# A change to a kernel

A Trainium2 kernel in raw Bass. Each change is traced through the code before it is run; then its result is given, and at the end why.

## The inputs

From the reference program:

~~~python
D_MODEL = 1024
BATCH = 1
SEQ = 256
DEPTH = 2
MLA_HEADS = 6
MLA_NOPE = 64
MLA_ROPE = 32
MLA_V = 64
MLA_Q_RANK = 256
MLA_KV_RANK = 128
MLA_WIDTH = MLA_HEADS * MLA_V
LRU_WIDTH = 384
LRU_BLOCKS = 6
LRU_BLOCK = LRU_WIDTH // LRU_BLOCKS
LRU_C = 8.0
CONV_WIDTH = 4
CONV_PAD = (1, 2)
SWA_Q_HEADS = 4
SWA_KV_HEADS = 2
SWA_HEAD_DIM = 64
SWA_WINDOW = 128
SWA_WIDTH = SWA_Q_HEADS * SWA_HEAD_DIM
MIX_WIDTH = MLA_WIDTH + LRU_WIDTH + SWA_WIDTH
BLOCK_Q = 128
ROPE_THETA = 10000.0
EPS = 1e-6
NEG_BIG = -1e30
IN_SPLITS = (MLA_Q_RANK, MLA_KV_RANK, MLA_ROPE,
             SWA_WIDTH, SWA_KV_HEADS * SWA_HEAD_DIM, SWA_KV_HEADS * SWA_HEAD_DIM,
             LRU_WIDTH, LRU_WIDTH)
IN_WIDTH = 1696
PEER_HEADS = 8
PEER_NKEYS = 128
PEER_EXPERTS = PEER_NKEYS * PEER_NKEYS
PEER_DKEY = 256
PEER_TOPK = 16
PEER_CHUNK = 128
kernel_name = 'hybrid_mla_rglru_swa_peer_encoder'
~~~

The reference program's inputs, by name, type and shape:

~~~text
x: float32 [1, 256, 1024]
positions: int32 [1, 256]
norm_mix: float32 [2, 1024]
w_in: float32 [2, 1024, 1696]
q_norm: float32 [2, 256]
w_uq: float32 [2, 256, 576]
kv_norm: float32 [2, 128]
w_ukv: float32 [2, 128, 768]
conv_w: float32 [2, 4, 384]
conv_b: float32 [2, 384]
lru_wa: float32 [2, 2, 6, 64, 64]
lru_ba: float32 [2, 2, 6, 64]
lru_wx: float32 [2, 2, 6, 64, 64]
lru_bx: float32 [2, 2, 6, 64]
lru_lambda: float32 [2, 2, 384]
swa_sink: float32 [2, 4]
grp_norm: float32 [2, 1024]
w_out: float32 [2, 1024, 1024]
norm_ffn: float32 [2, 1024]
peer_wq: float32 [2, 1024, 2048]
peer_subkeys: float32 [2, 2, 128, 128]
peer_u: float32 [2, 16384, 1024]
peer_v: float32 [2, 16384, 1024]
norm_final: float32 [1024]
~~~

## The kernel

This version passes the check below. Parts that the changes do not touch are left out, as marked.

~~~python
from contextlib import ExitStack
import numpy as np
import concourse.bass as bass
from concourse import mybir
EPS = 1e-6
NEG_BIG = -1e30
P = 128
D = 1024
DC = D // P
SEQ = 256
NT = SEQ // P
DEPTH = 2
H_MLA, NOPE, ROPE, V_MLA = 6, 64, 32, 64
QK = NOPE + ROPE
Q_RANK, KV_RANK = 256, 128
MLA_W = H_MLA * V_MLA
LRU_W = 384
LC = LRU_W // P
LRU_C = 8.0
HALO = 3
H_SWA, KV_SWA, HD = 4, 2, 64
SWA_W = H_SWA * HD
WINDOW = 128
IN_A = Q_RANK + KV_RANK + ROPE + SWA_W + 2 * KV_SWA * HD
IN_W = IN_A + 2 * LRU_W
SQ0 = Q_RANK + KV_RANK + ROPE
# ... lines 27 to 40 left out
I32 = mybir.dt.int32
# ... lines 42 to 45 left out
ROUND = 1.5 * 2.0 ** 23
TWO_PI_1, TWO_PI_2 = 6.28125, 0.00193500518798828125
TWO_PI_3 = 2 * np.pi - TWO_PI_1 - TWO_PI_2
PI_IN = 3.1415925
C_ID, C_IOTA, C_INV, C_MASK = 0, 128, 256, 304
C_EPS = C_MASK + NT * SEQ
C_W = C_EPS + 1
NF = HD // 2 + ROPE // 2
V_NMIX, V_NFFN, V_QN, V_KVN, V_GRP = 0, 8, 16, 18, 19
V_CW, V_CB, V_BA, V_BX, V_LAM, V_SINK = 27, 39, 42, 48, 54, 60
V_W = 64
def encoder(nc, x_in, pos_in, const_in, vec_in, w_in, w_uq, w_ukv, w_lru, w_out, w_q, sub_k,
            peer_u, peer_v, norm_f, x_spill, gates_dram, out):
    ctx = ExitStack()
    with ctx:
        def sem(name):
            return ctx.enter_context(nc.semaphore(name))
        base_byte = -(-nc.sbuf_base // 32) * 32
        ctx.enter_context(nc.sbuf_tensor("arena", [P, 53200], F32))
        def at(name, word, shape, dt=F32):
            return nc.alloc_sbuf_tensor_at(name, shape, dt, offset=base_byte + 4 * word)
        const = at("const", 0, [P, C_W])
        cos = at("cos", 824, [P, NT, NF])
        sin = at("sin", 920, [P, NT, NF])
        vec = at("vec", 1016, [P, V_W])
        skT = at("skT", 1080, [P, 2, NK])
        stat = at("stat", 1336, [P, 256])
        x = at("x", 1600, [P, NT, D])
        xT = at("xT", 3648, [P, DC, SEQ])
        mixT = at("mixT", 5696, [P, DC, SEQ])
        ARENA_A = 7744
        ARENA_B = ARENA_A + 32768
        win_a = at("win_a", ARENA_A, [P, DC, IN_A])
        win_b = at("win_b", ARENA_A + DC * IN_A, [P, DC, 2 * LRU_W])
        wq = at("wq", ARENA_A, [P, 2 * PH, DC, P])
        wout = at("wout", ARENA_A + 16384, [P, DC, D])
        wuq = at("wuq", ARENA_A + 24576, [P, 2, H_MLA * QK])
        wukv = at("wukv", ARENA_A + 25728, [P, H_MLA * (NOPE + V_MLA)])
        wlru = at("wlru", ARENA_A + 26496, [P, 12, P])
        xs = at("xs", ARENA_A + 28032, [P, NT, D])
        ropeA = at("ropeA", ARENA_A + 28032, [P, 384])
        ropeB = at("ropeB", ARENA_A + 28032 + 384, [P, 384])
        ones = at("ones", ARENA_A + 32384, [P, P])
        qb = at("qb", ARENA_A + 30080, [P, NT, H_MLA, QK])
# ... lines 90 to 94 left out
        xc = at("xc", ARENA_A + 784, [P, LC, SEQ])
        lr = at("lr", ARENA_A + 1552, [P, 2, LC, SEQ])
        li = at("li", ARENA_A + 3088, [P, 2, LC, SEQ])
        la = at("la", ARENA_A + 4624, [P, 2, LC, SEQ])
        lt = at("lt", ARENA_A + 6160, [P, 2, LC, SEQ])
        proj = at("proj", ARENA_B, [P, NT, IN_A])
        cT = at("cT", ARENA_B + 1856, [P, 3, SEQ])
        qkT = at("qkT", ARENA_B + 2624, [P, H_MLA, 2 * SEQ])
        vb = at("vb", ARENA_B + 5696, [P, NT, H_MLA, V_MLA])
        sT = at("sT", ARENA_B + 6464, [P, 6, SEQ])
# ... lines 105 to 110 left out
        x_back = at("x_back", ARENA_B, [P, NT, D])
# ... lines 112 to 129 left out
        x_lo = at("x_lo", 3648, [P, DC, SEQ], F32R)
        x_hi = at("x_hi", 5696, [P, DC, SEQ], F32R)
        bank = [ctx.enter_context(nc.psum_tensor(f"bank{b}", [P, 512], F32)) for b in range(8)]
# ... lines 133 to 144 stand in the diff
        s_nf, s_spill, s_back, s_out = sem("ld_nf"), sem("spilled"), sem("x_back"), sem("stored")
        ld_raw = [sem(f"ld_raw{s}") for s in range(RAWS)]
        zeroed, ones_ready = sem("zeroed"), sem("ones_ready")
        ang_ready, trig = sem("ang_ready"), sem("trig")
        x_ready, rms_ready, xs_ready, xT_ps, xT_ready = (
            sem(n) for n in ("x_ready", "rms_ready", "xs_ready", "xT_ps", "xT_ready"))
        proj_ps, proj_a, proj_d, lru_ps, lx_ready, lg_ready = (
            sem(n) for n in ("proj_ps", "proj_a", "proj_d", "lru_ps", "lx_ready", "lg_ready"))
        c_rms, cn_ready, cT_ps, cT_ready, q_ps, kv_ps, q_nope, q_rope, kv_a, k_rope, s_rope = (
# ... lines 154 to 167 stand in the diff
        xhi_ready, xlo_ready, one_eq, one_j_ready, one_i_ready, gate_ps, gate_ready = (
            sem(n) for n in ("xhi_ready", "xlo_ready", "one_eq", "one_j_ready", "one_i_ready", "gate_ps", "gate_ready"))
        hi_done, lo_done, blk_done, gelu_done, pf_done, p_hi, p_lo = (
            sem(n) for n in ("hi_done", "lo_done", "blk_done", "gelu_done", "pf_done", "p_hi", "p_lo"))
# ... lines 172 to 176 left out
        GB = GT // 2
        U_LOW = (HK - NG) // 4
        TURNS = HK // 4
        def lru_bank(j):
# ... lines 181 to 192 stand in the diff
                if lay == 0:
                    sp.dma_start(vec[:], vec_in[lay]).then_inc(s_vec, 16)
                    for c in range(DC):
                        sp.dma_start(win_a[:, c], w_in[lay, :, c * IN_A:(c + 1) * IN_A]).then_inc(s_win_a, 16)
                    sp.dma_start(win_b[:], w_in[lay, :, DC * IN_A:]).then_inc(s_win_b, 16)
                else:
                    sp.wait_ge(p_lo, halves(lay, 0) * HK // 2)
                sp.dma_start(wuq[:], w_uq[lay]).then_inc(s_wuq, 16)
                sp.dma_start(wukv[:], w_ukv[lay]).then_inc(s_wukv, 16)
                sp.wait_ge(zeroed, lay + 1)
                sp.dma_start(wlru[0:64, :, 0:64], w_lru[lay, 0:64]).then_inc(s_lru, 16)
                sp.dma_start(wlru[64:P, :, 64:P], w_lru[lay, 64:P]).then_inc(s_lru, 16)
                sp.dma_start(wout[:], w_out[lay]).then_inc(s_wout, 16)
                sp.dma_start(skT[:], sub_k[lay]).then_inc(s_sk, 16)
# ... lines 207 to 215 stand in the diff
                for half in range(2):
                    for table, run in ((peer_u, 0), (peer_v, HK)):
                        first = 1 if half == 0 and run == 0 else 0
# ... lines 219 to 244 left out
                        elif half and lay + 1 < DEPTH:
# ... lines 246 to 254 left out
                            sp.dma_start(win_b[:], w_in[lay + 1, :, DC * IN_A:]).then_inc(s_win_b, 16)
# ... lines 256 to 260 left out
                sp.dma_start(x_back[:], x_spill).then_inc(s_back, 16)
# ... lines 262 to 264 left out
            sp.dma_start(out, xs[:]).then_inc(s_out, 16)
            sp.wait_ge(s_out, 16)
        @block.tensor
        def _(pe):
# ... lines 269 to 281 stand in the diff
                pe.wait_ge(s_win_a, 16 * DC * (lay + 1))
                pe.wait_ge(xT_ready, 8 * (2 * lay + 1))
                HALF = IN_A // 2
                for n in range(NT):
                    for half in range(2):
                        for c in range(DC):
# ... lines 288 to 290 left out
                pe.wait_ge(s_win_b, 16 * (lay + 1))
# ... lines 292 to 303 left out
                pe.wait_ge(s_wuq, 16 * (lay + 1))
# ... lines 305 to 312 left out
                pe.wait_ge(lg_ready, 3 * (lay + 1))
                pe.wait_ge(s_wukv, 16 * (lay + 1))
                W3 = 3 * (NOPE + V_MLA)
                for n in range(NT):
# ... lines 317 to 322 stand in the diff
                pe.wait_ge(k_rope, 2 * (lay + 1))
                for h in range(H_MLA):
                    if h >= 4:
                        pe.wait_ge(qk_ready, H_MLA * lay + h - 3)
                    for w, src in enumerate((qb, kb)):
                        for n in range(NT):
# ... lines 329 to 351 stand in the diff
                        if h < H_MLA:
                            q_, k_ = qkT[0:QK, h, n * P:(n + 1) * P], qkT[0:QK, h, SEQ:]
                        else:
                            g = h - H_MLA
                            q_, k_ = sT[0:HD, g, n * P:(n + 1) * P], sT[0:HD, H_SWA + g // 2, :]
                        last = mm(bank[h % 2][:, n * SEQ:(n + 1) * SEQ], q_, k_, start=True, stop=True)
                    last.then_inc(sc_ps, 1)
                def transpose_p(h):
                    pe.wait_ge(p_ready, NH * lay + h + 1)
                    if h >= 2:
                        pe.wait_ge(pt_ready, NH * lay + h - 1)
# ... lines 363 to 367 left out
                def weigh_v(h):
                    pe.wait_ge(pt_ready, NH * lay + h + 1)
                    if h >= 2:
                        pe.wait_ge(o_done, NH * lay + h - 1)
                    for n in range(NT):
                        for kt in range(NT):
                            if h < H_MLA:
                                v_ = vb[:, kt, h, :]
                            else:
                                g = (h - H_MLA) // 2
                                v_ = proj[:, kt, SV0 + g * HD:SV0 + (g + 1) * HD]
                            last = mm(bank[6 + h % 2][:, n * HD:(n + 1) * HD],
                                      prT[:, h % 2, (kt * NT + n) * P:(kt * NT + n + 1) * P], v_,
                                      start=kt == 0, stop=kt == NT - 1)
                    last.then_inc(o_ps, 1)
                pe.wait_ge(qk_ready, H_MLA * (lay + 1))
                scores(0)
                for h in range(NH):
                    if h + 1 < NH:
                        scores(h + 1)
# ... lines 388 to 413 stand in the diff
                pe.wait_ge(s_sk, 16 * (lay + 1))
                pe.wait_ge(s_wq1, 16 * (lay + 1))
                def key_scores(i):
# ... lines 417 to 503 left out
                    for s in range(4):
                        v_block(s, V + HK - 4 + s, R + HK // 2 - 2 + s // 2, last_block=half == 1 and s == 3)
        @block.scalar
# ... lines 507 to 517 stand in the diff
                    for c in (2 * b, 2 * b + 1):
# ... lines 519 to 527 stand in the diff
                af(stat[:, 16:22], vec[:, V_LAM:V_LAM + 6], ACT.Abs)
# ... lines 529 to 534 stand in the diff
                    af(proj[:, 0, half * HALF:(half + 1) * HALF], bank[half][:, 0:HALF],
                       ACT.Copy).then_inc(proj_a, 1)
                act.wait_ge(proj_d, 2 * (lay + 1))
                act.drain()
                for w, (c0, c1) in enumerate(((0, Q_RANK), (Q_RANK, KR0))):
                    for n in range(NT):
                        af(xs[:, 0, 0:c1 - c0], proj[:, n, c0:c1], ACT.Square,
                           accum_out=stat[:, 4 + 2 * w + n:5 + 2 * w + n])
                        act.drain()
                af(stat[:, 8:10], stat[:, 4:6], ACT.Sqrt, bias=eps, scale=1.0 / Q_RANK)
                af(stat[:, 10:12], stat[:, 6:8], ACT.Sqrt, bias=eps, scale=1.0 / KV_RANK).then_inc(c_rms, 1)
# ... lines 546 to 550 left out
                for j in range(3):
                    g = V_QN + j if j < 2 else V_KVN
                    af(cT[:, j, :], bank[j // 2][:, (j % 2) * SEQ:(j % 2 + 1) * SEQ], ACT.Copy,
                       scale=vec[:, g:g + 1]).then_inc(cT_ready, 1)
                for n in range(NT):
                    for half in range(2):
                        act.wait_ge(q_ps, 4 * lay + 2 * n + half + 1)
                        b = bank[2 * n + half][:, 0:3 * QK].rearrange("p (h d) -> p h d", h=3)
                        af(qb[:, n, 3 * half:3 * half + 3, 0:NOPE], b[:, :, 0:NOPE], ACT.Copy).then_inc(q_nope, 1)
                for n in range(NT):
                    for half in range(2):
                        act.wait_ge(kv_ps, 4 * lay + 2 * n + half + 1)
# ... lines 563 to 585 stand in the diff
                    if h >= 2:
                        act.wait_ge(pt_ps, NH * lay + h - 1)
                    for n in range(NT):
                        src = bank[h % 2] if h < H_MLA else sw
                        last = af(pr[:, h % 2, n * SEQ:(n + 1) * SEQ], src[:, n * SEQ:(n + 1) * SEQ], ACT.Exp,
                                  bias=stat[:, 84 + 2 * h + n:85 + 2 * h + n],
                                  scale=QK ** -0.5 if h < H_MLA else 1.0,
                                  accum_out=stat[:, 104 + 2 * h + n:105 + 2 * h + n])
                        if h >= H_MLA:
                            g = V_SINK + h - H_MLA
# ... lines 596 to 618 stand in the diff
                    act.wait_ge(ld_raw[s], ld)
                    if type(q) is not int or q > 1:
                        act.wait_ge(blk_done, q - 1)
                    af(hl[s % 2][:, 0], raw[:, s], ACT.Copy).then_inc(hi_done, 1)
# ... lines 623 to 627 left out
                def activate(s, q, i):
                    act.wait_ge(blk_done, q + 1)
                    af(act_g[:, bass.ds(i * SEQ, SEQ)], bank[4 + s % 2][:, 0:SEQ], ACT.Gelu).then_inc(gelu_done, 1)
                def copy_gates(s, g, t0, stored):
                    for b in range(2):
# ... lines 633 to 635 left out
                        src = bank[6 + b][:].rearrange("p (t i) -> p t i", t=GB)
# ... lines 637 to 714 left out
            rms(2 * DEPTH)
        @block.vector
        def _(dve):
# ... lines 718 to 727 stand in the diff
                    dve.wait_ge(xT_ps, 4 * o_ + b + 1)
                    for c in (2 * b, 2 * b + 1):
                        ts(xT[:, c, :], bank[4 + b][:, (c % 2) * SEQ:(c % 2 + 1) * SEQ],
                           vec[:, gain + c:gain + c + 1], None, ALU.mult).then_inc(xT_ready, 1)
            def rotate(out1, out2, src, trig_n, heads, half):
                c0 = 0 if half == HD // 2 else HD // 2
                shape = [P, heads, 2, half]
                a = ropeA[:, 0:heads * 2 * half].rearrange("p (h w d) -> p h w d", h=heads, w=2)
                b = ropeB[:, 0:heads * 2 * half].rearrange("p (h w d) -> p h w d", h=heads, w=2)
                cs, sn = (t[:, trig_n, c0:c0 + half].unsqueeze(1).unsqueeze(1).broadcast_to(shape)
                          for t in (cos, sin))
                tt(a, src, cs, ALU.mult)
                tt(b, src, sn, ALU.mult)
                dve.drain()
                tt(out1, a[:, :, 0], b[:, :, 1], ALU.subtract)
# ... lines 743 to 772 stand in the diff
                u, z, z2, q, s8, n8 = (stat[:, 16 + 6 * k:22 + 6 * k] for k in (0, 3, 4, 5, 1, 2))
                ts(z, u, 2.0, None, ALU.add)
                dve.drain()
                v.reciprocal(z, z)
# ... lines 777 to 782 left out
                for k in range(8, 0, -1):
                    dve.drain()
                    stt(q, q, 1.0 / (2 * k + 1), z2, ALU.add, ALU.mult)
                ts(s8, vec[:, V_LAM:V_LAM + 6], -LRU_C, 0.0, ALU.mult, ALU.max)
                dve.drain()
                stt(q, q, 1.0, z, ALU.add, ALU.mult)
# ... lines 789 to 796 stand in the diff
                    cp(proj[:, 1, half * HALF:(half + 1) * HALF], bank[2 + half][:, 0:HALF]).then_inc(proj_d, 1)
                dve.wait_ge(lru_ps, 6 * (lay + 1))
                v.memset(lxp[:, :, 0:1], 0.0)
                v.memset(lxp[:, :, SEQ + 1:], 0.0)
                for c in range(LC):
                    cp(lxp[:, c, 1:SEQ + 1], lru_bank(c)).then_inc(lx_ready, 1)
# ... lines 803 to 811 left out
                dve.wait_ge(trig, 2)
                for n in range(NT):
                    src = proj[:, n, SQ0:SV0].rearrange("p (h w d) -> p h w d", h=6, w=2)
                    rotate(src[:, :, 0], src[:, :, 1], src, n, 6, HD // 2).then_inc(s_rope, 1)
                for n in range(NT):
                    src = proj[:, n, KR0:KR0 + ROPE].rearrange("p (h w d) -> p h w d", h=1, w=2)
# ... lines 818 to 831 stand in the diff
                        src = lxp[:, c, k:k + SEQ]
                        if k == 0:
                            last = ts(xc[:, c], src, w_, vec[:, V_CB + c:V_CB + c + 1], ALU.mult, ALU.add)
                        else:
                            last = stt(xc[:, c], src, w_, xc[:, c], ALU.mult, ALU.add)
# ... lines 837 to 845 stand in the diff
                    nm = stat[:, 84 + 2 * h:86 + 2 * h]
                    mx = stat[:, 64 + 2 * h:66 + 2 * h]
                    if h < H_MLA:
                        v.reduce_max(mx, bank[h % 2][:].rearrange("p (n k) -> p n k", n=NT), AX.X)
                        dve.drain()
                        ts(nm, mx, -QK ** -0.5, None, ALU.mult).then_inc(negm, 1)
                    else:
                        if h > H_MLA:
                            dve.wait_ge(p_ready, NH * lay + h)
# ... lines 855 to 860 left out
                def copy_pT(h):
# ... lines 862 to 864 left out
                    cp(prT[:, h % 2, :], bank[2 + h % 2][:]).then_inc(pt_ready, 1)
                def norm_o(h):
                    dve.wait_ge(o_ps, NH * lay + h + 1)
                    s_ = stat[:, 104 + 2 * h:106 + 2 * h]
# ... lines 869 to 873 left out
                    for n in range(NT):
                        last = ts(o[:, n, h * HD:(h + 1) * HD], bank[6 + h % 2][:, n * HD:(n + 1) * HD],
                                  stat[:, 104 + 2 * h + n:105 + 2 * h + n], None, ALU.mult)
                    last.then_inc(o_done, 1)
# ... lines 878 to 900 stand in the diff
                    dve.drain()
                    tt(f[0], f[0], lg[:].rearrange("p c t -> p (c t)"), ALU.mult)
                    dve.drain()
                    tt(lt[:, 0].rearrange("p c t -> p (c t)"), f[0], f[0], ALU.mult).then_inc(osq_ready, 1)
                row_max(0)
                for h in range(NH):
                    if h + 1 < NH:
                        row_max(h + 1)
# ... lines 909 to 936 stand in the diff
                for n in range(NT):
# ... lines 938 to 947 stand in the diff
                    dve.wait_ge(hi_done, q + 1)
                    tt(hl[s % 2][:, 1], raw[:, s], hl[s % 2][:, 0], ALU.subtract).then_inc(lo_done, 1)
                def top16(val, idx, src, work):
                    v.max(val[:, 0:8], src)
# ... lines 952 to 1106 left out
                        if s == 1:
                            split_p(1, R + HK // 2 - 1, HK - 2)
                dve.wait_ge(blk_done, q0(lay + 1, 0))
                dve.wait_ge(s_back, 16 * (lay + 1))
# ... lines 1111 to 1119 stand in the diff
            for n in range(NT):
                tt(xs[:, n, :], xs[:, n, :], norm_fb[:], ALU.mult).then_inc(final, 1)
        @block.gpsimd
        def _(pool):
            for lay in range(DEPTH):
                if lay:
# ... lines 1126 to 1131 stand in the diff
                    if i >= 2:
                        pool.wait_ge(top2, PH * lay + i - 1)
                    for a0, a1, nb, c0 in ((0, PA, TOP, 0), (PA, TOP, PB, PA * TOP)):
                        sh = [P, NT, a1 - a0, nb]
# ... lines 1136 to 1150 left out
def kernel(**inputs):
# ... lines 1152 to 1159 left out
    const = np.zeros((P, C_W), np.float32)
# ... lines 1161 to 1168 left out
    vec = np.concatenate(
# ... lines 1170 to 1197 left out
~~~

## The check

Each version is built for the chip and then run in the instruction-level simulator with its race detector on. The run must end, and the outputs must be finite and agree with the reference within bounds. A version can fail by a data race, a semaphore race, a deadlock, NaN or inf, wrong values, a read of memory that it has not written, or a refusal by the build. The simulator fills memory that was never written with NaN and refuses most reads of bytes that still belong to an earlier tile.

## Change 1, to the kernel above

~~~diff
--- before.py
+++ after.py
@@ -133,12 +133,12 @@
         ident = const[:, C_ID:C_ID + P]
         iota = const[:, C_IOTA:C_IOTA + NK]
         eps = const[:, C_EPS:C_EPS + 1]
-        ang = at("ang", ARENA_B, [P, 5, NT, NF])
-        posi = at("posi", ARENA_B + 600, [P, NT], I32)
-        posf = at("posf", ARENA_B + 608, [P, NT])
+        ang = at("ang", ARENA_B + 12096, [P, 5, NT, NF])
+        posi = at("posi", ARENA_B + 12576, [P, NT], I32)
+        posf = at("posf", ARENA_B + 12584, [P, NT])
         norm_fb = at("norm_fb", ARENA_A, [P, D])
-        s_const, s_pos, s_x, s_vec, s_win_a, s_win_b, s_wuq, s_wukv, s_lru, s_wout, s_wq1, s_wq0, s_sk = (
-            sem("ld_" + n) for n in ("const", "pos", "x", "vec", "win_a", "win_b", "wuq", "wukv", "lru",
+        s_const, s_pos, s_x0, s_x1, s_vec, s_win_a, s_win_b, s_wuq, s_wukv, s_lru, s_wout, s_wq1, s_wq0, s_sk = (
+            sem("ld_" + n) for n in ("const", "pos", "x0", "x1", "vec", "win_a", "win_b", "wuq", "wukv", "lru",
                                      "wout", "wq1", "wq0", "sk"))
         final = sem("final")
         gates_out, gates_back = [sem(f"gates_out{s}") for s in range(2)], sem("gates_back")
@@ -154,14 +154,14 @@
             sem(n) for n in ("c_rms", "cn_ready", "cT_ps", "cT_ready", "q_ps", "kv_ps", "q_nope", "q_rope",
                              "kv_a", "k_rope", "s_rope"))
         qk_ps, qk_ready, sT_ps, sT_ready = (sem(n) for n in ("qk_ps", "qk_ready", "sT_ps", "sT_ready"))
-        lam_u, lam_ready, xc_ready, gates_ps, gates_ready, a_ready, t_ready, bq_ready, b_root = (
+        lam_u, lam_ready, xc_ready, gates_ps, gates_ready, a_ready, ix_ready, aix_ready, b_root, b_ready = (
             sem(n) for n in ("lam_u", "lam_ready", "xc_ready", "gates_ps", "gates_ready", "a_ready",
-                             "t_ready", "bq_ready", "b_root"))
+                             "ix_ready", "aix_ready", "b_root", "b_ready"))
         osq_ready, osum_ps, orms = sem("osq_ready"), sem("osum_ps"), sem("orms")
         sc_ps, negm, p_ready, pt_ps, pt_ready, o_ps, o_done = (
             sem(n) for n in ("sc_ps", "negm", "p_ready", "pt_ps", "pt_ready", "o_ps", "o_done"))
-        o_rms, on_ready, oT_ps, mix_a, mix_d, out_ps, x_mid = (
-            sem(n) for n in ("o_rms", "on_ready", "oT_ps", "mix_a", "mix_d", "out_ps", "x_mid"))
+        o_rms, on_ready, oT_ps, mix_a, mix_d, out_ps = (
+            sem(n) for n in ("o_rms", "on_ready", "oT_ps", "mix_a", "mix_d", "out_ps"))
         ph_q, ph_qT, ph_s, top1, cand_ready, top2, ge_in, ge_out, eg_ready, egT_ps, egT_ready = (
             sem(n) for n in ("ph_q", "ph_qT", "ph_s", "top1", "cand_ready", "top2", "ge_in", "ge_out",
                              "eg_ready", "egT_ps", "egT_ready"))
@@ -181,12 +181,14 @@
             c = j % LC
             return bank[4 + 2 * (j // LC) + c // 2][:, (c % 2) * SEQ:(c % 2 + 1) * SEQ]
         def mix_bank(j):
-            b, w = (j // 2, j % 2) if j < 3 else (2, j - 3)
+            b, w = (4 + j // 2, j % 2) if j < 3 else (6, j - 3)
             return bank[b][:, w * SEQ:(w + 1) * SEQ]
+        osum = bank[5][:, SEQ:]
         block = ctx.enter_context(nc.Block())
         @block.sync
         def _(sp):
-            sp.dma_start(x[:], x_in).then_inc(s_x, 16)
+            for n, s_ in enumerate((s_x0, s_x1)):
+                sp.dma_start(x[:, n], x_in[:, n]).then_inc(s_, 16)
             sp.dma_start(const[:], const_in).then_inc(s_const, 16)
             sp.dma_start(posi[:], pos_in).then_inc(s_pos, 16)
             for lay in range(DEPTH):
@@ -207,9 +209,9 @@
                 sp.wait_ge(lru_ps, 6 * (lay + 1))
                 sp.wait_ge(proj_ps, 4 * (lay + 1))
                 sp.dma_start(wq[:, PH:], w_q[lay, :, PH:]).then_inc(s_wq1, 16)
-                sp.wait_ge(mix_d, 5 * (lay + 1))
+                sp.wait_ge(mix_d, 5 * lay + 3)
                 sp.dma_start(wq[:, 0:PH], w_q[lay, :, 0:PH]).then_inc(s_wq0, 16)
-                sp.wait_ge(x_mid, 4 * (lay + 1))
+                sp.wait_ge(x_ready, 4 * lay + 2)
                 sp.dma_start(x_spill, x[:]).then_inc(s_spill, 16)
                 for s in range(RAWS):
                     sp.dma_start(raw[:, s], peer_u[lay, s]).then_inc(ld_raw[s], 16)
@@ -269,13 +271,13 @@
             mm = nc.tensor.matmul
             tr = nc.tensor.transpose
             def transpose_x(o_):
-                pe.wait_ge(xs_ready, 2 * (o_ + 1))
-                for c in range(DC):
-                    b, w = bank[4 + c // 2], (c % 2) * SEQ
-                    for n in range(NT):
+                for n in range(NT):
+                    pe.wait_ge(xs_ready, 2 * o_ + n + 1)
+                    for c in range(DC):
+                        b, w = bank[4 + c // 2], (c % 2) * SEQ
                         last = tr(b[:, w + n * P:w + (n + 1) * P], xs[:, n, c * P:(c + 1) * P], ident)
-                    if c % 2:
-                        last.then_inc(xT_ps, 1)
+                        if c % 2 and n:
+                            last.then_inc(xT_ps, 1)
             pe.wait_ge(s_const, 16)
             for lay in range(DEPTH):
                 transpose_x(2 * lay)
@@ -317,6 +319,15 @@
                     for half in range(2):
                         mm(bank[4 + 2 * n + half][:, 0:W3], cT[:, 2, n * P:(n + 1) * P],
                            wukv[:, half * W3:(half + 1) * W3], start=True, stop=True).then_inc(kv_ps, 1)
+                pe.wait_ge(xc_ready, lay + 1)
+                pe.wait_ge(s_lru, 32 * (lay + 1))
+                for g in range(12):
+                    if g % 2 == 0 and g < 8:
+                        pe.wait_ge(kv_a, 4 * lay + g // 2 + 1)
+                    elif g % 2 == 0:
+                        pe.wait_ge(gates_ready, 12 * lay + g - 6)
+                    mm(bank[4 + (g // 2) % 4][:, (g % 2) * SEQ:(g % 2 + 1) * SEQ], wlru[:, g, :],
+                       xc[:, g % LC, :], start=True, stop=True).then_inc(gates_ps, 1)
                 pe.wait_ge(q_nope, 4 * (lay + 1))
                 pe.wait_ge(q_rope, 4 * (lay + 1))
                 pe.wait_ge(kv_a, 4 * (lay + 1))
@@ -329,23 +340,21 @@
                             last = tr(bank[h % 4][0:QK, w * SEQ + n * P:w * SEQ + (n + 1) * P],
                                       src[:, n, h, :], ident)
                     last.then_inc(qk_ps, 1)
-                pe.wait_ge(s_rope, 2 * (lay + 1))
-                for j in range(H_SWA + KV_SWA):
-                    for n in range(NT):
-                        last = tr(bank[4 + j // 2][0:HD, (j % 2) * SEQ + n * P:(j % 2) * SEQ + (n + 1) * P],
-                                  proj[:, n, SQ0 + j * HD:SQ0 + (j + 1) * HD], ident)
-                    if j % 2:
-                        last.then_inc(sT_ps, 1)
-                pe.wait_ge(xc_ready, lay + 1)
-                pe.wait_ge(s_lru, 32 * (lay + 1))
-                pe.wait_ge(sT_ready, 3 * (lay + 1))
-                for g in range(12):
-                    if g >= 4:
-                        pe.wait_ge(gates_ready, 12 * lay + 2 * (g // 2) - 2)
-                    mm(bank[4 + (g // 2) % 2][:, (g % 2) * SEQ:(g % 2 + 1) * SEQ], wlru[:, g, :],
-                       xc[:, g % LC, :], start=True, stop=True).then_inc(gates_ps, 1)
+                def windowed_T(k):
+                    if k == 0:
+                        pe.wait_ge(s_rope, 2 * (lay + 1))
+                        pe.wait_ge(gates_ready, 12 * (lay + 1))
+                    if k == 2:
+                        pe.wait_ge(sT_ready, 3 * lay + 1)
+                    for j in (2 * k, 2 * k + 1):
+                        for n in range(NT):
+                            last = tr(bank[4 + k % 2][0:HD, (j % 2) * SEQ + n * P:(j % 2) * SEQ + (n + 1) * P],
+                                      proj[:, n, SQ0 + j * HD:SQ0 + (j + 1) * HD], ident)
+                    last.then_inc(sT_ps, 1)
                 NH = H_MLA + H_SWA
                 def scores(h):
+                    if h == H_MLA:
+                        pe.wait_ge(sT_ready, 3 * (lay + 1))
                     if h >= 2:
                         pe.wait_ge(p_ready, NH * lay + h - 1)
                     for n in range(NT):
@@ -388,26 +397,42 @@
                     transpose_p(h)
                     if h:
                         weigh_v(h - 1)
-                weigh_v(NH - 1)
+                    if 1 <= h < 4:
+                        windowed_T(h - 1)
                 pe.wait_ge(ones_ready, lay + 1)
                 pe.wait_ge(osq_ready, lay + 1)
                 for c in range(LC):
-                    last = mm(bank[4][:, 0:SEQ], ones[:], lt[:, 0, c, :], start=c == 0, stop=c == LC - 1)
+                    last = mm(osum, ones[:], lt[:, 0, c, :], start=c == 0, stop=c == LC - 1)
                 last.then_inc(osum_ps, 1)
-                pe.wait_ge(on_ready, 2 * (lay + 1))
-                for j in range(5):
+                def mixed_T(blocks):
+                    for j in blocks:
+                        for n in range(NT):
+                            last = tr(mix_bank(j)[:, n * P:(n + 1) * P],
+                                      o[:, n, j * P:(j + 1) * P], ident)
+                    last.then_inc(oT_ps, 1)
+                pe.wait_ge(on_ready, 2 * lay + 1)
+                mixed_T((0, 1, 2))
+                weigh_v(NH - 1)
+                def out_chunk(n, half, c):
+                    return mm(bank[2 * n + half][:], mixT[:, c, n * P:(n + 1) * P],
+                              wout[:, c, half * 512:(half + 1) * 512], start=c == 0, stop=c == DC - 1)
+                pe.wait_ge(s_wout, 16 * (lay + 1))
+                for c in range(6):
+                    if c < 3:
+                        pe.wait_ge(mix_a, 3 * lay + c + 1)
+                    else:
+                        pe.wait_ge(mix_d, 5 * lay + c - 2)
                     for n in range(NT):
-                        last = tr(mix_bank(j)[:, n * P:(n + 1) * P],
-                                  o[:, n, j * P:(j + 1) * P], ident)
-                last.then_inc(oT_ps, 1)
+                        for half in range(2):
+                            out_chunk(n, half, c)
+                    if c == 3:
+                        pe.wait_ge(on_ready, 2 * (lay + 1))
+                        mixed_T((3, 4))
                 pe.wait_ge(mix_d, 5 * (lay + 1))
-                pe.wait_ge(mix_a, 3 * (lay + 1))
-                pe.wait_ge(s_wout, 16 * (lay + 1))
                 for n in range(NT):
                     for half in range(2):
-                        for c in range(DC):
-                            last = mm(bank[4 + 2 * n + half][:], mixT[:, c, n * P:(n + 1) * P],
-                                      wout[:, c, half * 512:(half + 1) * 512], start=c == 0, stop=c == DC - 1)
+                        for c in (6, 7):
+                            last = out_chunk(n, half, c)
                         last.then_inc(out_ps, 1)
                 transpose_x(2 * lay + 1)
                 pe.wait_ge(xT_ready, 8 * (2 * lay + 2))
@@ -507,11 +532,15 @@
         def _(act):
             af = nc.scalar.activation
             def rms(o_):
-                act.wait_ge(x_ready, 4 * (o_ + 1))
-                for n in range(NT):
+                for n in range(NT):
+                    if o_:
+                        act.wait_ge(x_ready, 2 * (o_ - 1) + n + 1)
+                    else:
+                        act.wait_ge((s_x0, s_x1)[n], 16)
                     af(xs[:, n, :], x[:, n, :], ACT.Square, accum_out=stat[:, n:n + 1])
-                act.drain()
-                af(stat[:, 2:4], stat[:, 0:2], ACT.Sqrt, bias=eps, scale=1.0 / D).then_inc(rms_ready, 1)
+                    act.drain()
+                    af(stat[:, 2 + n:3 + n], stat[:, n:n + 1], ACT.Sqrt, bias=eps,
+                       scale=1.0 / D).then_inc(rms_ready, 1)
             def copy_xT(o_, gain):
                 for b in (0, 2):
                     act.wait_ge(xT_ps, 4 * o_ + b + 1)
@@ -519,9 +548,6 @@
                         af(xT[:, c, :], bank[4 + b][:, (c % 2) * SEQ:(c % 2 + 1) * SEQ], ACT.Copy,
                            scale=vec[:, gain + c:gain + c + 1]).then_inc(xT_ready, 1)
             act.wait_ge(s_const, 16)
-            act.wait_ge(ang_ready, 1)
-            af(sin[:], ang[:, 1], ACT.Sin).then_inc(trig, 1)
-            af(cos[:], ang[:, 2], ACT.Sin).then_inc(trig, 1)
             for lay in range(DEPTH):
                 rms(2 * lay)
                 act.wait_ge(s_vec, 16 * (lay + 1))
@@ -529,6 +555,10 @@
                 act.drain()
                 af(stat[:, 16:22], stat[:, 16:22], ACT.Exp, scale=-1.0).then_inc(lam_u, 1)
                 copy_xT(2 * lay, V_NMIX)
+                if lay == 0:
+                    act.wait_ge(ang_ready, 1)
+                    af(sin[:], ang[:, 1], ACT.Sin).then_inc(trig, 1)
+                    af(cos[:], ang[:, 2], ACT.Sin).then_inc(trig, 1)
                 HALF = IN_A // 2
                 for half in range(2):
                     act.wait_ge(proj_ps, 4 * lay + half + 1)
@@ -563,23 +593,23 @@
                         b = bank[4 + 2 * n + half][:, 0:3 * (NOPE + V_MLA)].rearrange("p (h d) -> p h d", h=3)
                         af(kb[:, n, 3 * half:3 * half + 3, 0:NOPE], b[:, :, 0:NOPE], ACT.Copy)
                         af(vb[:, n, 3 * half:3 * half + 3, :], b[:, :, NOPE:], ACT.Copy).then_inc(kv_a, 1)
-                for h in range(H_MLA):
-                    act.wait_ge(qk_ps, H_MLA * lay + h + 1)
-                    af(qkT[0:QK, h, :], bank[h % 4][0:QK, :], ACT.Copy).then_inc(qk_ready, 1)
                 for g in range(12):
                     d, kind, c = g // 6, (g // 3) % 2, g % 3
                     act.wait_ge(gates_ps, 12 * lay + 2 * (g // 2) + 2)
                     v0 = (V_BX if kind else V_BA) + 3 * d + c
-                    af((li if kind else lr)[:, d, c, :], bank[4 + (g // 2) % 2][:, (g % 2) * SEQ:(g % 2 + 1) * SEQ],
+                    af((li if kind else lr)[:, d, c, :], bank[4 + (g // 2) % 4][:, (g % 2) * SEQ:(g % 2 + 1) * SEQ],
                        ACT.Sigmoid, bias=vec[:, v0:v0 + 1]).then_inc(gates_ready, 1)
-                act.drain()
+                for h in range(H_MLA):
+                    act.wait_ge(qk_ps, H_MLA * lay + h + 1)
+                    af(qkT[0:QK, h, :], bank[h % 4][0:QK, :], ACT.Copy).then_inc(qk_ready, 1)
                 act.wait_ge(lam_ready, lay + 1)
-                for g in range(6):
-                    last = af(la[:, g // 3, g % 3, :], lr[:, g // 3, g % 3, :], ACT.Exp, scale=stat[:, 28 + g:29 + g])
-                last.then_inc(a_ready, 1)
-                for g in range(6):
-                    last = af(lr[:, g // 3, g % 3, :], lr[:, g // 3, g % 3, :], ACT.Tanh, scale=stat[:, 22 + g:23 + g])
-                last.then_inc(t_ready, 1)
+                def square_o(w, c0, c1):
+                    for n in range(NT):
+                        af(xs[:, 0, 0:c1 - c0], o[:, n, c0:c1], ACT.Square,
+                           accum_out=stat[:, 164 + 2 * w + n:165 + 2 * w + n])
+                        act.drain()
+                    af(stat[:, 168 + 2 * w:170 + 2 * w], stat[:, 164 + 2 * w:166 + 2 * w], ACT.Sqrt, bias=eps,
+                       scale=1.0 / (c1 - c0)).then_inc(o_rms, 1)
                 NH = H_MLA + H_SWA
                 for h in range(NH):
                     act.wait_ge(negm, NH * lay + h + 1)
@@ -596,23 +626,24 @@
                             last = af(stat[:, 124 + 2 * h + n:125 + 2 * h + n], vec[:, g:g + 1], ACT.Exp,
                                       bias=stat[:, 84 + 2 * h + n:85 + 2 * h + n])
                     last.then_inc(p_ready, 1)
+                    if h < 6:
+                        af(la[:, h // 3, h % 3, :], lr[:, h // 3, h % 3, :], ACT.Exp,
+                           scale=stat[:, 28 + h:29 + h]).then_inc(a_ready, 1)
+                        af(lr[:, h // 3, h % 3, :], lr[:, h // 3, h % 3, :], ACT.Tanh, scale=stat[:, 22 + h:23 + h])
                     if h == 6:
-                        act.wait_ge(bq_ready, lay + 1)
-                        af(lr[:], lr[:], ACT.Sqrt, scale=2.0).then_inc(b_root, 1)
-                act.wait_ge(o_done, NH * (lay + 1))
-                for w, (c0, c1) in enumerate(((0, MLA_W), (MLA_W, MLA_W + SWA_W))):
-                    for n in range(NT):
-                        af(xs[:, 0, 0:c1 - c0], o[:, n, c0:c1], ACT.Square,
-                           accum_out=stat[:, 164 + 2 * w + n:165 + 2 * w + n])
                         act.drain()
-                af(stat[:, 168:170], stat[:, 164:166], ACT.Sqrt, bias=eps, scale=1.0 / MLA_W)
-                af(stat[:, 170:172], stat[:, 166:168], ACT.Sqrt, bias=eps, scale=1.0 / SWA_W).then_inc(o_rms, 1)
+                        af(lr[:], lr[:], ACT.Sqrt).then_inc(b_root, 1)
+                    if h == 8:
+                        act.wait_ge(o_done, NH * lay + H_MLA)
+                        square_o(0, 0, MLA_W)
                 act.wait_ge(osum_ps, lay + 1)
-                af(lt[:, 1, 0, :], bank[4][:, 0:SEQ], ACT.Sqrt, bias=eps, scale=1.0 / LRU_W).then_inc(orms, 1)
-                act.wait_ge(oT_ps, lay + 1)
+                af(lt[:, 1, 0, :], osum, ACT.Sqrt, bias=eps, scale=1.0 / LRU_W).then_inc(orms, 1)
+                act.wait_ge(oT_ps, 2 * lay + 1)
                 for j in range(3):
                     af(mixT[:, j, :], mix_bank(j), ACT.Copy,
                        scale=vec[:, V_GRP + j:V_GRP + j + 1]).then_inc(mix_a, 1)
+                act.wait_ge(o_done, NH * (lay + 1))
+                square_o(1, MLA_W, MLA_W + SWA_W)
                 rms(2 * lay + 1)
                 copy_xT(2 * lay + 1, V_NFFN)
                 def split_hi(s, q, ld):
@@ -718,10 +749,10 @@
             v = nc.vector
             cp, tt, ts, stt = v.tensor_copy, v.tensor_tensor, v.tensor_scalar, v.scalar_tensor_tensor
             def scale_x(o_):
-                dve.wait_ge(rms_ready, o_ + 1)
-                v.reciprocal(stat[:, 2:4], stat[:, 2:4])
-                dve.drain()
-                for n in range(NT):
+                for n in range(NT):
+                    dve.wait_ge(rms_ready, 2 * o_ + n + 1)
+                    v.reciprocal(stat[:, 2 + n:3 + n], stat[:, 2 + n:3 + n])
+                    dve.drain()
                     ts(xs[:, n, :], x[:, n, :], stat[:, 2 + n:3 + n], None, ALU.mult).then_inc(xs_ready, 1)
             def copy_xT(o_, gain):
                 for b in (1, 3):
@@ -743,30 +774,29 @@
                 r = tt(out2, a[:, :, 1], b[:, :, 0], ALU.add)
                 dve.drain()
                 return r
-            dve.wait_ge(s_pos, 16)
-            dve.wait_ge(s_const, 16)
-            cp(posf[:], posi[:])
-            dve.drain()
-            for n in range(NT):
-                ts(ang[:, 0, n], const[:, C_INV:C_INV + NF], posf[:, n:n + 1], None, ALU.mult)
-            dve.drain()
-            for w, quarter in ((1, 0.0), (2, 0.25)):
-                ts(ang[:, 3], ang[:, 0], 1.0 / (2 * np.pi), quarter, ALU.mult, ALU.add)
-                dve.drain()
-                ts(ang[:, 3], ang[:, 3], ROUND, ROUND, ALU.add, ALU.subtract)
-                dve.drain()
-                src = ang[:, 0]
-                for part in (TWO_PI_1, TWO_PI_2, TWO_PI_3):
-                    stt(ang[:, w], ang[:, 3], -part, src, ALU.mult, ALU.add)
-                    src = ang[:, w]
+            def angles():
+                dve.wait_ge(s_pos, 16)
+                dve.wait_ge(s_const, 16)
+                cp(posf[:], posi[:])
+                dve.drain()
+                for n in range(NT):
+                    ts(ang[:, 0, n], const[:, C_INV:C_INV + NF], posf[:, n:n + 1], None, ALU.mult)
+                dve.drain()
+                for w, quarter in ((1, 0.0), (2, 0.25)):
+                    ts(ang[:, 3], ang[:, 0], 1.0 / (2 * np.pi), quarter, ALU.mult, ALU.add)
                     dve.drain()
-                ts(ang[:, w], ang[:, w], quarter * 2 * np.pi, PI_IN, ALU.add, ALU.min)
-                dve.drain()
-                ts(ang[:, w], ang[:, w], -PI_IN, None, ALU.max)
-            dve.drain()
-            cp(ang[:, 4], ang[:, 3]).then_inc(ang_ready, 1)
-            dve.wait_ge(s_x, 16)
-            v.memset(stat[:, 12:13], 0.0).then_inc(x_ready, 4)
+                    ts(ang[:, 3], ang[:, 3], ROUND, ROUND, ALU.add, ALU.subtract)
+                    dve.drain()
+                    src = ang[:, 0]
+                    for part in (TWO_PI_1, TWO_PI_2, TWO_PI_3):
+                        stt(ang[:, w], ang[:, 3], -part, src, ALU.mult, ALU.add)
+                        src = ang[:, w]
+                        dve.drain()
+                    ts(ang[:, w], ang[:, w], quarter * 2 * np.pi, PI_IN, ALU.add, ALU.min)
+                    dve.drain()
+                    ts(ang[:, w], ang[:, w], -PI_IN, None, ALU.max)
+                dve.drain()
+                cp(ang[:, 4], ang[:, 3]).then_inc(ang_ready, 1)
             for lay in range(DEPTH):
                 scale_x(2 * lay)
                 dve.wait_ge(lam_u, lay + 1)
@@ -789,8 +819,11 @@
                 dve.drain()
                 stt(s8, q, 2 * LRU_C, s8, ALU.mult, ALU.add)
                 dve.drain()
-                ts(n8, s8, -1.0, None, ALU.mult).then_inc(lam_ready, 1)
+                ts(n8, s8, -1.0, None, ALU.mult)
+                ts(s8, s8, 0.5, None, ALU.mult).then_inc(lam_ready, 1)
                 copy_xT(2 * lay, V_NMIX)
+                if lay == 0:
+                    angles()
                 HALF = IN_A // 2
                 for half in range(2):
                     dve.wait_ge(proj_ps, 4 * lay + 2 + half + 1)
@@ -818,14 +851,6 @@
                     rotate(src[:, :, 0], src[:, :, 1], src, n, 1, ROPE // 2)
                     cp(kb[:, n, :, NOPE:], proj[:, n, KR0:KR0 + ROPE].unsqueeze(1)
                        .broadcast_to([P, H_MLA, ROPE])).then_inc(k_rope, 1)
-                for n in range(NT):
-                    for half in range(2):
-                        dve.wait_ge(q_nope, 4 * lay + 2 * n + half + 1)
-                        src = (bank[2 * n + half][:, 0:3 * QK].rearrange("p (h d) -> p h d", h=3)[:, :, NOPE:]
-                               .rearrange("p h (w d) -> p h w d", w=2))
-                        dst = qb[:, n, 3 * half:3 * half + 3, NOPE:]
-                        rotate(dst[:, :, 0:ROPE // 2], dst[:, :, ROPE // 2:], src, n, 3,
-                               ROPE // 2).then_inc(q_rope, 1)
                 for k in range(HALO + 1):
                     for c in range(LC):
                         w_ = vec[:, V_CW + LC * k + c:V_CW + LC * k + c + 1]
@@ -837,9 +862,18 @@
                     if k < HALO:
                         dve.drain()
                 last.then_inc(xc_ready, 1)
-                for j in range(3):
-                    dve.wait_ge(sT_ps, 3 * lay + j + 1)
-                    cp(sT[0:HD, 2 * j:2 * j + 2].rearrange("p a t -> p (a t)"), bank[4 + j][0:HD, :]).then_inc(sT_ready, 1)
+                for n in range(NT):
+                    for half in range(2):
+                        dve.wait_ge(q_nope, 4 * lay + 2 * n + half + 1)
+                        src = (bank[2 * n + half][:, 0:3 * QK].rearrange("p (h d) -> p h d", h=3)[:, :, NOPE:]
+                               .rearrange("p h (w d) -> p h w d", w=2))
+                        dst = qb[:, n, 3 * half:3 * half + 3, NOPE:]
+                        rotate(dst[:, :, 0:ROPE // 2], dst[:, :, ROPE // 2:], src, n, 3,
+                               ROPE // 2).then_inc(q_rope, 1)
+                def copy_sT(k):
+                    dve.wait_ge(sT_ps, 3 * lay + k + 1)
+                    cp(sT[0:HD, 2 * k:2 * k + 2].rearrange("p a t -> p (a t)"),
+                       bank[4 + k % 2][0:HD, :]).then_inc(sT_ready, 1)
                 NH = H_MLA + H_SWA
                 def row_max(h):
                     dve.wait_ge(sc_ps, NH * lay + h + 1)
@@ -878,23 +912,18 @@
                 def flat(t):
                     return t[:].rearrange("p d c t -> p (d c t)")
                 def lru_gain():
-                    dve.wait_ge(t_ready, lay + 1)
-                    ts(flat(lt), flat(lr), 1.0, None, ALU.add)
-                    dve.drain()
-                    v.reciprocal(flat(lt), flat(lt))
-                    dve.drain()
-                    tt(flat(lr), flat(lr), flat(lt), ALU.mult).then_inc(bq_ready, 1)
-                    tt(li[:].rearrange("p d c t -> p d (c t)"), li[:].rearrange("p d c t -> p d (c t)"),
-                       xc[:].rearrange("p c t -> p (c t)").unsqueeze(1).broadcast_to([P, 2, LC * SEQ]), ALU.mult)
-                def lru_scan():
-                    dve.wait_ge(b_root, lay + 1)
-                    dve.wait_ge(a_ready, lay + 1)
-                    tt(flat(li), flat(li), flat(lr), ALU.mult)
-                    dve.drain()
+                    dve.wait_ge(a_ready, 6 * (lay + 1))
+                    dve.wait_ge(ix_ready, lay + 1)
+                    stt(flat(li), flat(la), 1.0, flat(li), ALU.add, ALU.mult).then_inc(aix_ready, 1)
+                def lru_scan(d):
+                    dve.wait_ge(b_ready, lay + 1)
                     for c in range(LC):
-                        v.tensor_tensor_scan(lr[:, 0, c, :], la[:, 0, c, :], li[:, 0, c, :], 0.0, ALU.mult, ALU.add)
-                        v.tensor_tensor_scan(lr[:, 1, c, ::-1], la[:, 1, c, ::-1], li[:, 1, c, ::-1], 0.0,
-                                             ALU.mult, ALU.add)
+                        if d == 0:
+                            v.tensor_tensor_scan(lr[:, 0, c, :], la[:, 0, c, :], li[:, 0, c, :], 0.0,
+                                                 ALU.mult, ALU.add)
+                        else:
+                            v.tensor_tensor_scan(lr[:, 1, c, ::-1], la[:, 1, c, ::-1], li[:, 1, c, ::-1], 0.0,
+                                                 ALU.mult, ALU.add)
                 def lru_out():
                     f = [lr[:, d].rearrange("p c t -> p (c t)") for d in range(2)]
                     tt(f[0], f[0], f[1], ALU.add)
@@ -909,28 +938,34 @@
                     copy_pT(h)
                     if h:
                         norm_o(h - 1)
-                    if h == 3:
+                    if 1 <= h < 4:
+                        copy_sT(h - 1)
+                    if h == 6:
                         lru_gain()
                     if h == 7:
-                        lru_scan()
+                        lru_scan(0)
+                    if h == 8:
+                        lru_scan(1)
+                        dve.drain()
+                        lru_out()
+                def scale_o(w, c0, c1):
+                    dve.wait_ge(o_rms, 2 * lay + w + 1)
+                    r_ = stat[:, 168 + 2 * w:170 + 2 * w]
+                    v.reciprocal(r_, r_)
+                    dve.drain()
+                    for n in range(NT):
+                        last = ts(o[:, n, c0:c1], o[:, n, c0:c1], r_[:, n:n + 1], None, ALU.mult)
+                    last.then_inc(on_ready, 1)
+                scale_o(0, 0, MLA_W)
                 norm_o(NH - 1)
-                lru_out()
-                dve.wait_ge(lg_ready, 3 * (lay + 1))
-                dve.wait_ge(o_rms, lay + 1)
-                v.reciprocal(stat[:, 168:172], stat[:, 168:172])
-                dve.drain()
-                for w, (c0, c1) in enumerate(((0, MLA_W), (MLA_W, MLA_W + SWA_W))):
-                    for n in range(NT):
-                        last = ts(o[:, n, c0:c1], o[:, n, c0:c1], stat[:, 168 + 2 * w + n:169 + 2 * w + n], None,
-                                  ALU.mult)
-                    last.then_inc(on_ready, 1)
                 dve.wait_ge(orms, lay + 1)
                 v.reciprocal(lt[:, 1, 0, :], lt[:, 1, 0, :])
                 dve.drain()
                 for c in range(LC):
                     stt(mixT[:, 3 + c, :], lr[:, 0, c, :], vec[:, V_GRP + 3 + c:V_GRP + 4 + c], lt[:, 1, 0, :],
                         ALU.mult, ALU.mult).then_inc(mix_d, 1)
-                dve.wait_ge(oT_ps, lay + 1)
+                scale_o(1, MLA_W, MLA_W + SWA_W)
+                dve.wait_ge(oT_ps, 2 * (lay + 1))
                 for j in (3, 4):
                     ts(mixT[:, 3 + j, :], mix_bank(j),
                        vec[:, V_GRP + 3 + j:V_GRP + 4 + j], None, ALU.mult).then_inc(mix_d, 1)
@@ -938,10 +973,8 @@
                     for half in range(2):
                         dve.wait_ge(out_ps, 4 * lay + 2 * n + half + 1)
                         w = x[:, n, half * 512:(half + 1) * 512]
-                        r = tt(w, w, bank[4 + 2 * n + half][:], ALU.add)
-                        r.then_inc(x_mid, 1)
-                dve.drain()
-                v.memset(stat[:, 12:13], 0.0).then_inc(x_ready, 4)
+                        last = tt(w, w, bank[2 * n + half][:], ALU.add)
+                    last.then_inc(x_ready, 1)
                 scale_x(2 * lay + 1)
                 copy_xT(2 * lay + 1, V_NFFN)
                 def split_lo(s, q):
@@ -1111,9 +1144,8 @@
                 for n in range(NT):
                     for half in range(2):
                         w = slice(half * 512, (half + 1) * 512)
-                        tt(x[:, n, w], x_back[:, n, w], bank[2 * n + half][:], ALU.add)
-                dve.drain()
-                v.memset(stat[:, 12:13], 0.0).then_inc(x_ready, 4)
+                        last = tt(x[:, n, w], x_back[:, n, w], bank[2 * n + half][:], ALU.add)
+                    last.then_inc(x_ready, 1)
             scale_x(2 * DEPTH)
             dve.wait_ge(s_nf, 16)
             dve.drain()
@@ -1126,6 +1158,15 @@
                     pool.wait_ge(p_lo, halves(lay, 0) * HK // 2)
                 nc.gpsimd.memset(wlru[:], 0.0).then_inc(zeroed, 1)
                 nc.gpsimd.memset(ones[:], 1.0).then_inc(ones_ready, 1)
+                pool.wait_ge(gates_ready, 12 * (lay + 1))
+                two = li[:].rearrange("p d c t -> p d (c t)")
+                nc.gpsimd.tensor_tensor(two, two, xc[:].rearrange("p c t -> p (c t)").unsqueeze(1)
+                                        .broadcast_to([P, 2, LC * SEQ]), ALU.mult).then_inc(ix_ready, 1)
+                pool.wait_ge(aix_ready, lay + 1)
+                pool.wait_ge(b_root, lay + 1)
+                nc.gpsimd.tensor_tensor(li[:].rearrange("p d c t -> p (d c t)"),
+                                        li[:].rearrange("p d c t -> p (d c t)"),
+                                        lr[:].rearrange("p d c t -> p (d c t)"), ALU.mult).then_inc(b_ready, 1)
                 for i in range(PH):
                     h = (i + PH // 2) % PH
                     pool.wait_ge(top1, 16 * lay + 2 * i + 2)
~~~

### Trace

1. Hunks in order.
- `ang`, `posi`, `posf` move to ARENA_B + 12096, 12576 and 12584. `s_x` becomes `s_x0`, `s_x1`.
- Semaphores `t_ready`, `bq_ready`, `x_mid` go. `ix_ready`, `aix_ready`, `b_ready` come.
- `mix_bank` moves from banks 0-2 to banks 4-6. `osum` is `bank[5][:, SEQ:]`.
- SP: x loads in two halves; `wq[:, 0:PH]` waits `mix_d` 5·lay+3; the spill waits `x_ready` 4·lay+2.
- PE: `transpose_x` goes by n; gate matmuls move after kv on banks 4-7; `windowed_T` enters the head loop on banks 4, 5; `mixed_T` is split; the output product uses banks 0-3.
- ACT: per-n `rms`, later Sin, sigmoids earlier, Exp/Tanh inside the heads, `square_o` split.
- DVE: per-n `scale_x`, `angles()` later, halved `s8`, conv before q rotation, new LRU pieces, `scale_o`.
- Pool: two multiplies on `li`.

2. Do the new `ang` bytes fit? ARENA_B is 40512. `posf` ends at 40512 + 12586 = 53098 words, below 53200. `proj` spans 0 to 1856 and `sT` ends at 8000. The neighbours at lines 105 to 110 are left out. `angles()` runs after `copy_xT(0)` on DVE, and ACT's Sin comes after its own `copy_xT`, so `ang_ready` arrives. DVE still has `dve.wait_ge(trig, 2)` before rotation.

3. x counts. `rms(0)` waits `s_x0`, then `s_x1`; DVE reads x[:, n] only after `rms_ready` 2·o_+n+1, which follows that ACT wait. `x_ready` rises by 2 per residual add. `rms(1)` waits 1, 2; `rms(2)` waits 3, 4; `rms(4)` waits 7, 8, and the total is 8. SP waits 2, then 6. All meet the right add.

4. `transpose_x(1)`: n=0 waits `xs_ready` 3, n=1 waits 4. Increments need odd c and n=1, so there are 4, at banks 4, 5, 6, 7. `copy_xT` waits 4·o_+b+1, after both n. DVE's `scale_x` follows its last reads of banks 6 and 7, and ACT's `rms` follows its mix copies, so the banks are free.

5. Gate matmuls. g=0, 2, 4, 6 use banks 4, 5, 6, 7 after `kv_a` 1, 2, 3, 4, exactly the bank each kv copy frees. g=8 reuses bank 4 after `gates_ready` 2; g=10 reuses bank 5 after 4. ACT waits for both halves of a bank. `xc_ready` comes from DVE before the q rotation and needs neither `qk_ps` nor the gates, so there is no cycle.

6. The `act.drain()` after the sigmoids is gone; is Exp's read of `lr` ordered? h=0, 1, 2 read what g=0, 1, 2 wrote. PE waited `gates_ready` 4 at g=10 before it raised `qk_ps`, which ACT waits on. h=3 reads g=6's result: `negm` 4 needs `sc_ps` 4, and `scores(3)` is issued after `windowed_T(0)`, which waited `gates_ready` 12. The chain covers g=6, 7, 8. `Sqrt` at h=6 follows a drain.

7. LRU algebra. `n8` keeps the full −s8, then s8 is halved. With t = tanh(s8·r/2) = (1−a)/(1+a), 1−a² = t(1+a)², so √t·(1+a)·i·x is right. Pool multiplies by `xc`, DVE makes (la+1)·li after `a_ready` 6 and `ix_ready`, Pool multiplies by `lr` after `aix_ready` and `b_root`, and DVE scans after `b_ready`. All Pool operands are in SBUF, which satisfies the Trainium skill's ban on PSUM for GpSimd. `lru_scan(1)`, a drain and `lru_out` follow in order.

8. `windowed_T`: k=0 bank 4, k=1 bank 5, both after `gates_ready` 12; k=2 bank 4 after `sT_ready` 1. DVE copies at h=1, 2, 3 and `scores(6)`, issued at h=5, waits for all three. No deadlock.

9. End of the heads, layer 0. PE: `weigh_v(8)`, waits `osq_ready`, writes `osum` (bank 5, columns 256 to 511), raises `osum_ps`. Then `pe.wait_ge(on_ready, 2 * lay + 1)` and `mixed_T((0, 1, 2))`. Here `mix_bank(2)` is b = 4 + 1 = 5, columns 0 to 255. ACT meanwhile does `act.wait_ge(osum_ps, lay + 1)` and reads `osum` from bank 5. Does anything hold the PE transposes of j=2 until that read ends?

10. Follow `on_ready` 1. `scale_o(0)` raises it after `o_rms` 1, which `square_o(0, ...)` raises on ACT at h == 8, before ACT's h=9 work and before the `osum` read. DVE runs `copy_pT(9)` and `norm_o(8)` before it, needing `p_ready` 10 and `o_ps` 9 at most, still ahead of the read. The read is announced by `orms`, and only DVE waits on that, after `scale_o(0)` and `norm_o(NH - 1)`. PE never waits on `orms` before `mixed_T`. So ACT's read of bank 5 and PE's write of bank 5, on all four quadrants, have no edge between them. The columns are disjoint, but the Trainium skill's PSUM page says a TensorE write against a ScalarE read in one bank and quadrant collides at disjoint columns too, and asks for guarding by bank.

11. Could timing hide it? PE runs three `osum` matmuls while DVE finishes `norm_o(8)` and two 384-wide scalings; ACT's 256-column read then sits close to the transposes of j=0, 1, 2. Nothing forces separation. In contrast, the old `osum` sat in bank 4 and the old mix banks were 0-2, so the pair is new.

12. Remaining waits. `out_chunk` c=0..2 wait `mix_a` 1..3, c=3..5 wait `mix_d` 1..3. `mixed_T((3, 4))` uses bank 6 after `on_ready` 2; `norm_o(8)` read it earlier. ACT's `square_o(1)` waits `o_done` 10, and PE's `weigh_v(9)` is issued before that is needed, so no cycle. Banks 0-3 are free once `weigh_v(9)` has waited `pt_ready` 10. `wq[:, 0:PH]` overwrites `lr` and `lt` after `mix_d` 3, their last reads.

13. Weighing: counts, algebra and deadlock paths close. The one open pair is ACT's `osum` read against PE's transposes into `mix_bank(2)`, both bank 5. Its values would still come out right in separate columns, so the expected report is a PSUM bank conflict. The remaining doubt is whether the detector works by bank or by bytes.

Verdict before the run: it fails with a data race (chance of passing: 36 in 100).

### Result

The version failed with a data race.

~~~text
PsumBankConflict: PSUM bank conflict (core 0): Activation READ(bank5) and the earlier PE WRITE(bank5) both use PSUM bank 5, partitions 0-31, and nothing orders them: the earlier instruction is PE instruction #267 and engine Activation is only synchronized with PE instructions through #261.
Prior Instruction I-1286 :  PE Matmult out=[dt.float32@bank5_set+128:[[512, 128], [1, 128]]] in=[dt.float32@const_49_set:[[817, 128], [1, 128]], dt.float32@o_85_set+896:[[1280, 128], [1, 128]]] start_tensor_calc=True stop_tensor_calc=True is_transpose=True tile_size=(128, 128) tile_position=(0, 0)  update:S[oT_ps]++1
Current Instruction I-4837 : ACT Activation wait:S[osum_ps]>=1 out=[dt.float32@lt_79_set+768:[[1536, 128], [1, 256]]] in=[dt.float32@bank5_set+256:[[512, 128], [1, 256]], dt.float32@const_49_set+816:[[817, 128], [1, 1]], 0.0026041666666666665, 0] func=ActivationFunctionType.Sqrt  update:S[orms]++1
~~~

## Trying a fix

Steps 9 to 11 found this fault. PE #267 is the transpose into bank5+128, so `mix_bank(2)` for n=1; the Activation Sqrt reads bank5+256, which is `osum`. ACT knows PE only through #261. PE has to wait for `orms`, which that read raises.

~~~diff
--- before.py
+++ after.py
@@ -412,4 +412,5 @@
                     last.then_inc(oT_ps, 1)
                 pe.wait_ge(on_ready, 2 * lay + 1)
+                pe.wait_ge(orms, lay + 1)
                 mixed_T((0, 1, 2))
                 weigh_v(NH - 1)
~~~

`orms` reaches lay + 1 only when the Sqrt has read `osum`, so the transposes into bank 5 come after it. The new wait closes no cycle: ACT needs `osum_ps`, raised earlier by PE, and its tenth head needs nothing from `weigh_v(NH - 1)` or `mixed_T`. The count rises once per layer. The remaining risk is a fault hidden behind this stop, in the output product, layer 1 or the left-out lines; the printed waits there close. Chance of passing: 85 in 100.

The patched version passed the check.

The run confirms that `pe.wait_ge(orms, lay + 1)` orders the bank 5 pair and closes no cycle; the patched version was not run on a chip. The patch cures the fault. It gives up the overlap of ACT's `osum` read with all six transposes and `weigh_v(NH - 1)`, though only j=2 shares the bank. The wait could stand before j=2 alone, which was not tried. No hunk was tested alone.

## Why change 1 failed

The rule that decides the case is the PSUM page's in the Trainium skill: a TensorE write and a ScalarE read are kept apart by bank and quadrant, not by address.

Before the change the sum was in bank 4 and `mix_bank` used banks 0-2. The `out_ps` products reached bank 4 only after the `mix_d` waits, which follow `orms`.

A chip would be harmed if the accesses overlap: the page gives `PSUM_COLLISION` for this pair.

The trace in hindsight. Steps 9 and 10 decided it: bank 5 is shared, and `on_ready` 1 does not depend on the `osum` read.

Step 13 is false where it says "Its values would still come out right in separate columns": the PSUM page says colliding reads mostly return wrong data, at disjoint columns too. Its doubt, whether the detector works "by bank or by bytes", is settled: by bank.

Step 2 rested on left-out lines for the neighbours of `ang`; the patched version leaves that placement unchanged and passed. No second fault was named.

To carry over. When PSUM regions are reassigned so that two of them share a bank, check every pair of accesses by two engines that meet in one quadrant of that bank, disjoint columns included, and find the wait that orders the two; here it was a pending ScalarE read and the next TensorE write.
